# A change to a kernel

A Trainium2 kernel in raw Bass. Each change is traced through the code before it is run; then its result is given, and at the end why.

## The inputs

From the reference program:

~~~python
D_MODEL = 1024
BATCH = 1
SEQ = 512
DEPTH = 2
RET_HEADS = 4
RET_QK_DIM = 128
RET_V_DIM = 256
RET_QK_W = RET_HEADS * RET_QK_DIM
RET_V_W = RET_HEADS * RET_V_DIM
RET_CHUNK = 128
ROPE_BASE = 10000.0
POOL_WINDOWS = (2, 4, 8, 16)
POOL_GROUPS = 4
POOL_GROUP_DIM = D_MODEL // 8
POOL_W = POOL_GROUPS * POOL_GROUP_DIM
N_BRANCH = 2
IN_W = 2 * RET_QK_W + 2 * RET_V_W + POOL_W + N_BRANCH * D_MODEL
IN_SPLITS = (RET_QK_W, 2 * RET_QK_W, 2 * RET_QK_W + RET_V_W, 2 * RET_QK_W + 2 * RET_V_W,
             2 * RET_QK_W + 2 * RET_V_W + POOL_W, 2 * RET_QK_W + 2 * RET_V_W + POOL_W + D_MODEL)
N_EXPERTS = 16
N_GROUPS = 4
EXPERTS_PER_GROUP = N_EXPERTS // N_GROUPS
TOP_K = 2
D_EXPERT = D_MODEL // 2
MOE_BLOCK = 256
EPS = 1e-6
kernel_name = "hybrid_retention_pool_grouped_moe_adaln"
_drawn_inputs = setup_inputs
def setup_inputs(seed: int = 0) -> dict:
    key = jax.random.key(seed)
    ks = jax.random.split(key, 20)
    f32 = jnp.float32
    nrm = lambda k, shape, sc: jax.random.normal(k, shape, f32) * sc
    return {
        "x": nrm(ks[0], (BATCH, SEQ, D_MODEL), 1.0),
        "c": nrm(ks[1], (BATCH, D_MODEL), 1.0),
        "w_ada": nrm(ks[2], (DEPTH, D_MODEL, 6 * D_MODEL), 0.5 * D_MODEL ** -0.5),
        "b_ada": nrm(ks[3], (DEPTH, 6 * D_MODEL), 0.02),
        "norm1_g": 1.0 + nrm(ks[4], (DEPTH, D_MODEL), 0.02),
        "norm2_g": 1.0 + nrm(ks[5], (DEPTH, D_MODEL), 0.02),
        "w_in": nrm(ks[6], (DEPTH, D_MODEL, IN_W), D_MODEL ** -0.5),
        "w_ret_o": nrm(ks[7], (DEPTH, RET_V_W, D_MODEL), RET_V_W ** -0.5),
        "pool_w": nrm(ks[8], (DEPTH, POOL_GROUPS, POOL_GROUP_DIM, POOL_GROUP_DIM), POOL_GROUP_DIM ** -0.5),
        "pool_scale": 1.0 + nrm(ks[9], (DEPTH, POOL_W), 0.1),
        "w_pool_o": nrm(ks[10], (DEPTH, POOL_W, D_MODEL), POOL_W ** -0.5),
        "w_out": nrm(ks[11], (DEPTH, D_MODEL, D_MODEL), D_MODEL ** -0.5),
        "w_router": nrm(ks[12], (D_MODEL, N_EXPERTS), D_MODEL ** -0.5),
        "b_router": nrm(ks[13], (N_EXPERTS,), 0.01),
        "w_e_gate": nrm(ks[14], (DEPTH, N_EXPERTS, D_MODEL, D_EXPERT), D_MODEL ** -0.5),
        "w_e_up": nrm(ks[15], (DEPTH, N_EXPERTS, D_MODEL, D_EXPERT), D_MODEL ** -0.5),
        "w_e_down": nrm(ks[16], (DEPTH, N_EXPERTS, D_EXPERT, D_MODEL), D_EXPERT ** -0.5),
        "final_g": 1.0 + nrm(ks[17], (D_MODEL,), 0.02),
    }
def setup_inputs(seed=0):
    import zlib
    import numpy as np
    out = dict(_drawn_inputs(seed))
    spreads = {}
    factors = {}
    for name, (base, spread) in spreads.items():
        noise = np.random.default_rng([zlib.crc32(name.encode()), seed]).standard_normal(out[name].shape)
        drawn = base * np.exp(spread * noise) if base else spread * noise
        out[name] = __import__('jax').numpy.asarray(drawn.astype(out[name].dtype))
    for name, factor in factors.items():
        out[name] = (out[name] * factor).astype(out[name].dtype)
    return out
~~~

## The kernel

This version passes the check below. Parts that the changes do not touch are left out, as marked.

~~~python
from contextlib import ExitStack
import numpy as np
import concourse.bass as bass
from concourse import mybir
F32 = mybir.dt.float32
F32R = mybir.dt.float32r
I32 = mybir.dt.int32
ALU = mybir.AluOpType
ACT = mybir.ActivationFunctionType
AX = mybir.AxisListType.X
P = 128
D = 1024
T = 512
DEPTH = 2
NT = T // P
HEADS = 4
DK = 128
DV = 256
WINDOWS = (2, 4, 8, 16)
NE = 16
# ... lines 21 to 26 left out
GROUPS = [("q", 4), ("k", 4), ("v0", 4), ("v1", 4), ("u", 4), ("g0", 4), ("g1", 4), ("ap0", 4), ("ar0", 4),
          ("P0", 2), ("R0", 4), ("ap1", 4), ("P1", 2), ("ar1", 4), ("R1", 4), ("O0", 4), ("O1", 4)]
NAMES = [g for g, _ in GROUPS]
# ... lines 30 to 32 left out
NGROUP = len(GROUPS)
# ... lines 34 to 36 left out
NADA = 12
# ... lines 38 to 84 left out
CONST_AT = {}
NCONST = 0
for _name, _n in CONST_WIDTH:
    CONST_AT[_name] = (NCONST, _n)
# ... lines 89 to 128 left out
    both = np.stack([np.concatenate([cos, cos], 1), np.concatenate([-sin, sin], 1)])
    return np.ascontiguousarray(both.reshape(2, NT, P, DK).transpose(2, 0, 1, 3).astype(np.float32))
def build(nc, w, x_in, c_in, consts, rotary, ada_rows, pool_w, pool_scale, final_g, out):
    mod = nc.dram_tensor("mod_rows", (DEPTH * NADA, 512), F32, kind="Internal").ap()
# ... lines 133 to 137 left out
    with ExitStack() as ctx:
        def sem(name):
            return ctx.enter_context(nc.semaphore(name))
        at = (nc.sbuf_base + 63) // 64 * 64
        def region(kib):
            nonlocal at
            at += int(kib * 1024)
            return at - int(kib * 1024)
        def sb(name, shape, dtype, offset):
            return nc.alloc_sbuf_tensor_at(name, shape, dtype, offset=offset)
# ... lines 148 to 154 left out
        A = region(32)
# ... lines 156 to 195 left out
        h_nat = sb("h_nat", [P, 2, D], F32, Dr)
        h2 = [sb(f"h2_{t}", [P, D], F32, o) for t, o in enumerate((Dr, Dr + 4096, A, A + 4096))]
        hot0 = sb("hot0", [P, NT, P], F32, A + 28672)
        sig_ret = sb("sig_ret", [P, NT, 512], F32, Dr)
        xg = [sb(f"xg{s}", [P, D], F32, at_s) for s, at_s in enumerate((A, A + 4096, Dr, Dr + 4096))]
        shift_row = sb("shift_row", [P, D], F32, region(4))
        scale_row = sb("scale_row", [P, D], F32, region(4))
        gate_row = sb("gate_row", [P, D], F32, region(4))
        ada_acc = sb("ada_acc", [P, 2, 512], F32, region(4))
        ada_add = sb("ada_add", [P, 2, P], F32, region(1))
        ada_row = sb("ada_row", [P, P], F32, region(0.5))
        tmp = sb("tmp", [P, 2, 512], F32, region(4))
        const_at = region(-(-NCONST * 4 // 64) / 16)
        const = sb("const", [P, NCONST], F32, const_at)
        before_r = sb("before_r", [P, P], F32R, const_at + 4 * CONST_AT["before"][0])
        pw = sb("pw", [P, 4, P], F32, region(2))
        def small(name, n, dtype=F32):
            return sb(name, [P, n], dtype, region(((n * 4 + 63) // 64) * 64 / 1024))
        router_at = B + 8192
        def router_small(name, n, dtype=F32):
            nonlocal router_at
# ... lines 217 to 222 stand in the diff
        y_ss = small("y_ss", 16)
        y_std = small("y_std", 16)
        y_rs = small("y_rs", 16)
        x_ss = small("x_ss", 4)
        x_ss0 = small("x_ss0", 4)
        x_ms0 = small("x_ms0", 4)
        x_std = small("x_std", 4)
        x_rs = small("x_rs", 4)
# ... lines 231 to 236 left out
        lg_parts = router_small("lg_parts", T)
# ... lines 238 to 261 left out
        def k(name):
            o, n = CONST_AT[name]
            return const[:, o:o + n]
        ps = ctx.enter_context(nc.psum_tensor("ps", [P, 8, 512], F32))
        ident = k("ident")
# ... lines 267 to 272 left out
        acc_free = sem("acc_free")
        unit_ready = sem("unit_ready")
        unit_hi = sem("unit_hi")
        unit_free = sem("unit_free")
# ... lines 277 to 288 left out
        h_ready = sem("h_ready")
# ... lines 290 to 303 left out
        x_added = sem("x_added")
# ... lines 305 to 312 left out
        rope_landed = sem("rope_landed")
        pw_landed = sem("pw_landed")
# ... lines 315 to 321 stand in the diff
        max_off = sem("max_off")
        exp_done = sem("exp_done")
# ... lines 324 to 330 left out
        xgT_ready = sem("xgT_ready")
# ... lines 332 to 355 left out
        def acc_value(l, g, t):
            return l * (4 * NGROUP) + (4 * g + t + 1 + 4)
# ... lines 358 to 363 left out
        def _(sp):
            def load(piece, s, used):
# ... lines 366 to 369 left out
                sp.dma_start(raw[:, s], w[bass.ds(piece, 1)].rearrange("o p n -> (o p) n")).then_inc(landed[s], 16)
# ... lines 371 to 416 left out
        def _(act):
            act.sem_inc(state_ready, 3)
            act.dma_start(cond_raw[:], c_in).then_inc(c_landed, 16)
            act.dma_start(first_rows[:].rearrange("p a b n -> p (a b n)"),
                          ada_rows[0:4].rearrange("a n -> (a n)").unsqueeze(0)).then_inc(first_rows_landed, 16)
# ... lines 422 to 425 left out
            act.activation(ones_r[:], k("ones"), ACT.Copy)
            act.activation(spare[:], k("eps"), ACT.Sqrt)
            def hi(l, q, r):
                act.wait_ge(landed[r % RAW_SLOTS], land_value(l, r))
                act.wait_ge(w_used, l * PROD + (q + 1))
                act.activation(w_hi[:, q % W_SLOTS], raw[:, r % RAW_SLOTS], ACT.Copy).then_inc(w_hi_ready, 1)
# ... lines 432 to 436 left out
            def first_half_squares(t):
                act.activation(squares[:, 0:512], x[:, t, 0:512], ACT.Square, accum_out=x_ss0[:, t:t + 1])
# ... lines 439 to 459 stand in the diff
                act.activation(dst, ps[:, bank].rearrange("p (a b) -> p a b", a=4) if len(dst.shape) == 3 else ps[:, bank],
                               ACT.Copy, scale=scale).then_inc(unit_hi, 1)
# ... lines 462 to 464 left out
            def retention_head(l, h):
                for n in range(3):
                    i = 3 * h + n
                    act.wait_ge(kv_used, l * 12 + (i + 1 + 2))
                    act.activation(state[:, n], kv_sum[:, n], ACT.Copy, scale=GAMMA_C[h]).then_inc(state_ready, 1)
# ... lines 470 to 480 left out
            def acc_wait(l, g, t):
                if t < 3:
                    act.wait_ge(acc_ready, l * (3 * NGROUP) + (3 * g + t + 1))
                else:
                    act.wait_ge(w_used, w_done(l, LAST[NAMES[g]]))
            def read_group(l, g):
                name = NAMES[g]
                for t in range(NT):
                    if name == "k":
                        copy_rows(l, "k", t)
                    elif name in ("v0", "v1"):
# ... lines 492 to 497 left out
                        last.then_inc(acc_free, 1)
                    elif name == "u":
# ... lines 500 to 503 left out
                        act.activation(u[:, t], ps[:, t], ACT.Copy).then_inc(acc_free, 1)
# ... lines 505 to 508 left out
                    elif name in ("ap0", "ap1"):
                        acc_wait(l, g, t)
                        act.activation(merged[:, int(name[2]), t], ps[:, t], ACT.Sigmoid).then_inc(acc_free, 1)
                    elif name in ("ar0", "ar1"):
# ... lines 513 to 515 left out
                        act.activation(sig_ret[:, t], ps[:, t], ACT.Sigmoid).then_inc(acc_free, 1)
# ... lines 517 to 525 left out
            def copy_rows(l, name, t):
                g = NAMES.index(name)
                acc_wait(l, g, t)
                dst = (q_rot if name == "q" else k_rot)[:, t]
                act.activation(dst, ps[:, t], ACT.Copy).then_inc(acc_free, 1)
            def merged_high(l, b):
                act.wait_ge(merged_add, l * 8 + (b + 1))
                act.activation(hT_hi[:, b], merged[:, b // 4, b % 4], ACT.Copy).then_inc(merged_hi, 1)
            def during(l, name, j):
                if name == "q":
                    copy_rows(l, "q", j)
                elif name in ("v0", "v1"):
                    which, dst = ("q", qT) if name == "v0" else ("k", kT)
                    act.wait_ge(unit_ready, unit_value(l, which, j))
                    act.activation(dst[:, :, j * P:(j + 1) * P],
                                   ps[:, 4 + (UNIT0[which] + j) % 2].rearrange("p (a b) -> p a b", a=HEADS),
                                   ACT.Copy).then_inc(unit_free, 1)
# ... lines 543 to 552 left out
            def expert(l, e):
# ... lines 554 to 557 left out
                def hi_e(n):
# ... lines 559 to 565 left out
                    act.activation(w_hi[:, n % W_SLOTS], expert_piece(e, n), ACT.Copy).then_inc(w_hi_ready, 1)
# ... lines 567 to 569 left out
                def hidT(half):
                    act.wait_ge(hidT_ready, E * 2 + (half + 1))
                    act.activation(hidT_hi[:, 256 * half:256 * half + 256], ps[:, 6 + half, 0:256],
                                   ACT.Copy).then_inc(hidT_hi_ready, 1)
# ... lines 574 to 591 left out
            def gathered_hi(E, slot):
                for j in range(2):
                    act.wait_ge(xgT_ready, E * 2 + (j + 1 + 2))
                    act.activation(xgT_hi[:, slot, 512 * j:512 * j + 512], ps[:, 4 + j], ACT.Copy).then_inc(xgT_hi_ready, 1)
# ... lines 596 to 599 left out
            for t in range(NT):
                act.wait_ge(x_landed[t], 16)
                row_deviations(t)
                if t == 0:
                    act.wait_ge(first_sum, 3)
                    act.activation(shift_row[:, 512:1024], ps[:, 1], ACT.Copy).then_inc(first_copied, 1)
# ... lines 606 to 612 left out
            for l in range(DEPTH):
                if l:
                    for t in range(NT):
                        act.wait_ge(x_final, l * NT + (t + 1))
                        row_deviations(t)
                        norm_hi(l, "h1", t)
                for q in range(MIX):
                    g, j = piece_at(q)
                    during(l, NAMES[g], j)
                    if LAST[NAMES[g]] == q:
                        read_group(l, g)
                        misc(l, NAMES[g])
                    if q + W_SLOTS < MIX:
                        hi(l, q + W_SLOTS, RAW_OF_W[q + W_SLOTS])
                for t in range(NT):
# ... lines 628 to 640 stand in the diff
                for q in range(W_SLOTS):
                    hi(l, MIX + q, RAW_MIX + q)
# ... lines 643 to 672 left out
        def _(v):
            v.sem_inc(raw_used, 2 * RAW_SLOTS)
            v.sem_inc(y_copied, 1)
            v.sem_inc(acc_free, 4)
            v.sem_inc(unit_free, 2)
            v.sem_inc(kv_used, 2)
# ... lines 679 to 684 stand in the diff
            v.tensor_tensor(cond[:], cond[:], cond_raw[:], ALU.mult)
            v.drain()
            v.tensor_copy(cond_wide[:], cond[:].unsqueeze(2).broadcast_to([P, 8, P])).then_inc(cond_ready, 1)
# ... lines 688 to 717 left out
            for half in range(2):
# ... lines 719 to 722 left out
                cols = slice(512 * half, 512 * half + 512)
                v.scalar_tensor_tensor(scale_row[:, cols], ps[:, 2 + half], 1.0, scale_row[:, cols], ALU.add, ALU.mult)
# ... lines 725 to 728 left out
            def inverse_deviation(before, t):
                v.wait_ge(x_std_ready, before + (t + 1))
                v.reciprocal(x_rs[:, t:t + 1], x_std[:, t:t + 1])
                v.drain()
            def norm_tile(l, which, name, t):
                if t == 0 and (l or which):
                    v.wait_ge(norm_rows, l * 64 + 32 * which)
# ... lines 736 to 750 stand in the diff
            def norm_lo(l, name, t):
                for j in range(2):
                    unit_lo_half(l, name, 2 * t + j, hT_hi, hT_lo, t, j)
            def unit_lo_half(l, name, n, dst_hi, dst_lo, t, j):
                bank = 4 + (UNIT0[name] + n) % 2
                v.wait_ge(unit_hi, l * NSPLIT + (SPLIT0[name] + n + 1))
                where = (slice(None), slice(4 * j, 4 * j + 4), slice(t * P, (t + 1) * P))
                v.tensor_tensor(dst_lo[where], ps[:, bank].rearrange("p (a b) -> p a b", a=4), dst_hi[where],
                                ALU.subtract).then_inc(unit_free, 1)
            def acc_wait(l, g, t):
                if t < 3:
                    v.wait_ge(acc_ready, l * (3 * NGROUP) + (3 * g + t + 1))
                else:
                    v.wait_ge(w_used, w_done(l, LAST[NAMES[g]]))
            def read_group(l, g):
                name = NAMES[g]
                for t in range(NT):
                    if name in ("g0", "g1"):
# ... lines 769 to 771 left out
                        v.tensor_tensor(tmp[:, t % 2], tmp[:, t % 2], ps[:, t], ALU.mult).then_inc(acc_free, 1)
# ... lines 773 to 779 left out
                    elif name in ("P0", "P1"):
                        acc_wait(l, g, t)
                        v.wait_ge(acc_free, acc_value(l, NAMES.index("ap" + name[1]), t))
                        m = merged[:, int(name[1]), t]
                        v.tensor_tensor(m, m, ps[:, t], ALU.mult).then_inc(acc_free, 1)
                    elif name in ("R0", "R1"):
                        acc_wait(l, g, t)
                        v.wait_ge(acc_free, acc_value(l, NAMES.index("ar" + name[1]), t))
                        m = merged[:, int(name[1]), t]
                        v.tensor_tensor(sig_ret[:, t], sig_ret[:, t], ps[:, t], ALU.mult).then_inc(acc_free, 1)
                        v.drain()
                        v.tensor_tensor(m, m, sig_ret[:, t], ALU.add).then_inc(merged_add, 1)
            def read_output(l, half, t):
# ... lines 793 to 796 left out
                acc_wait(l, NGROUP - 2 + half, t)
                cols = slice(512 * half, 512 * half + 512)
                v.tensor_tensor(tmp[:, t % 2], ps[:, t], gate_row[:, cols], ALU.mult).then_inc(acc_free, 1)
                v.drain()
                v.tensor_tensor(x[:, t, cols], x[:, t, cols], tmp[:, t % 2], ALU.add).then_inc(x_added, 1)
            def retention_pair(l, h0):
                def mask(h):
                    v.wait_ge(score_ready, l * HEADS + (h + 1))
                    v.tensor_tensor(scores[:, h % 2].rearrange("p (n c) -> p n c", n=NT),
                                    ps[:, 4 + h % 2].rearrange("p (n c) -> p n c", n=NT),
                                    k("causal").unsqueeze(1).broadcast_to([P, NT, P]), ALU.mult).then_inc(score_masked, 1)
                def kv(h):
                    for n in range(3):
# ... lines 810 to 815 left out
                        else:
                            src = ps[:, 6, DV:2 * DV] if n == 1 else ps[:, 0, 0:DV]
                            v.scalar_tensor_tensor(kv_sum[:, n], kv_sum[:, n - 1], GAMMA_C[h], src, ALU.mult,
                                                   ALU.add).then_inc(kv_used, 1)
# ... lines 820 to 837 left out
            def rotary(l, name, t):
                if name == "q" and t == 0:
                    v.wait_ge(rope_landed, l * 16 + 16)
                v.wait_ge(acc_free, acc_value(l, NAMES.index(name), t))
                dst = (q_rot if name == "q" else k_rot)[:, t]
# ... lines 843 to 851 left out
                v.tensor_tensor(dst, dst, tmp[:, t % 2], ALU.add).then_inc(rot_done, 1)
# ... lines 853 to 855 left out
            def during(l, name, j):
# ... lines 857 to 874 left out
                elif name == "R1" and j < 2:
                    for b in (2 * j, 2 * j + 1):
                        merged_low(l, b)
            def misc(l, name):
                if name == "u":
                    retention_pair(l, 0)
                    for g in range(4):
                        v.wait_ge(unit_ready, unit_value(l, "mix", g))
                        v.tensor_copy(mixT[:, g], ps[:, 4 + (UNIT0["mix"] + g) % 2]).then_inc(unit_free, 1)
# ... lines 884 to 889 stand in the diff
            def ada_pieces(l, q):
                for a, j in ada_pieces_at(q):
# ... lines 892 to 900 left out
            def tt(dst, a, b, op):
                one = v.tensor_tensor(dst, a, b, op)
                v.drain()
                return one
# ... lines 905 to 910 left out
            def route_tokens(l):
                lg3 = lg[:].rearrange("p (t e) -> p t e", e=NE)
# ... lines 913 to 921 left out
                def wide(a, n=NE):
                    return a.unsqueeze(2).broadcast_to([P, NT, n])
                def first_largest(dst3, src3, biggest, n, rev):
                    tt(dst3, src3, wide(biggest, n), ALU.is_equal)
                    tt(dst3, dst3, rev.unsqueeze(1).broadcast_to([P, NT, n]), ALU.mult)
                    v.tensor_reduce(r1[:], dst3, AX, ALU.max)
# ... lines 928 to 935 stand in the diff
                v.wait_ge(exp_done, l + 1)
                v.tensor_tensor(pairs3[:, :, 0:3], pr4[:, :, 0:3], pr4[:, :, 1:4], ALU.add)
                v.tensor_tensor(pairs3[:, :, 3:5], pr4[:, :, 0:2], pr4[:, :, 2:4], ALU.add)
                tt(pairs3[:, :, 5:6], pr4[:, :, 0:1], pr4[:, :, 3:4], ALU.add)
# ... lines 940 to 944 left out
                group = s4b[:].unsqueeze(2).broadcast_to([P, NT * NG, 4])
                tt(rt4, pr4, group, ALU.mult)
# ... lines 947 to 954 left out
                v.tensor_tensor(chosen[:], hots[:, 0:64], hots[:, 64:128], ALU.add).then_inc(chosen_ready, 1)
                v.tensor_tensor(r1[:], top[:, 0:4], top[:, 4:8], ALU.add)
# ... lines 957 to 961 left out
                v.tensor_tensor(hotid[:].rearrange("p (s e) -> p s e", e=NE), hots[:].rearrange("p (s e) -> p s e", e=NE),
                                k("slotid").unsqueeze(2).broadcast_to([P, 2 * NT, NE]), ALU.mult)
                v.tensor_tensor(chosen_f[:], hots[:, 0:64], hots[:, 64:128], ALU.add)
                v.wait_ge(pos_ready, l + 1)
                v.tensor_copy(pos[:], ps[:, 7, 0:80])
                v.drain()
                for t in range(NT):
# ... lines 969 to 974 stand in the diff
                    for t in range(NT):
                        one = v.tensor_scalar(hot[:, j, t], k("iota"), posk[:, 4 * j + t:4 * j + t + 1], None, ALU.is_equal)
# ... lines 977 to 984 left out
                v.tensor_scalar(idx[:], ps[:, 6, 496:512], -1.0, None, ALU.add).then_inc(idx_ready, 1)
# ... lines 986 to 1029 left out
            def gathered_lo(E, slot, halves=(0, 1)):
                for j in halves:
                    v.wait_ge(xgT_hi_ready, E * 2 + (j + 1))
                    cols = slice(512 * j, 512 * j + 512)
                    v.tensor_tensor(xgT_lo[:, slot, cols], ps[:, 4 + j], xgT_hi[:, slot, cols],
                                    ALU.subtract).then_inc(xgT_lo_ready, 1)
            def expert(l, e):
# ... lines 1037 to 1048 left out
                def hidT(half):
                    v.wait_ge(hidT_hi_ready, E * 2 + (half + 1))
                    cols = slice(256 * half, 256 * half + 256)
                    v.tensor_tensor(hidT_lo[:, cols], ps[:, 6 + half, 0:256], hidT_hi[:, cols],
                                    ALU.subtract).then_inc(hidT_lo_ready, 1)
                def rows_out(before, half):
# ... lines 1055 to 1057 left out
                    cols = slice(512 * half, 512 * half + 512)
# ... lines 1059 to 1087 left out
            def combine(l, t, parts=(0, 1)):
# ... lines 1089 to 1092 left out
                if 1 in parts:
                    v.scalar_tensor_tensor(x[:, t], y_pair[:, t, 1], wts[:, 4 + t:5 + t], x[:, t], ALU.mult,
                                           ALU.add).then_inc(x_final, 1)
# ... lines 1096 to 1101 left out
            for l in range(DEPTH):
                if l == 0:
                    norm_tile(0, 0, "h1", 0)
# ... lines 1105 to 1109 left out
                        norm_tile(0, 0, "h1", t)
# ... lines 1111 to 1113 left out
                else:
                    combine(l - 1, 0)
                    combine(l - 1, 1, (0,))
                    norm_tile(l, 0, "h1", 0)
                    combine(l - 1, 1, (1,))
                    norm_lo(l, "h1", 0)
                    for t in range(1, NT):
                        norm_tile(l, 0, "h1", t)
                        if t + 1 < NT:
                            combine(l - 1, t + 1)
                        norm_lo(l, "h1", t)
                for q in range(LAST["O0"] + 1):
                    g, j = piece_at(q)
                    during(l, NAMES[g], j)
                    ada_pieces(l, q)
                    if LAST[NAMES[g]] == q:
                        read_group(l, g)
# ... lines 1131 to 1141 stand in the diff
                    if e == NE - 1:
                        before, count = overflow_blocks(v, l)
                    expert(l, e)
                with v.If(count > 0):
# ... lines 1146 to 1148 left out
                    with v.Fori(0, count) as slot:
                        b = slot + before
                        for j in range(2):
                            for t in range(NT):
                                one = v.tensor_scalar(o_hot[:, 4 * j + t], k("iota"), ov_base[:, 0:1],
                                                      slotf[:, 4 * j + t:4 * j + t + 1], ALU.add, ALU.is_equal)
                        v.drain()
                        v.tensor_scalar(ov_base[:], ov_base[:], float(CAP), None, ALU.add).then_inc(ov_step, 1)
                        v.wait_ge(ov_step, b * OV_STEPS + 2)
                        v.tensor_scalar(o_idx_any[:], ps[:, 6, 0:1], -1.0, 0.0, ALU.add, ALU.max)
                        v.tensor_scalar(o_idx[:], ps[:, 6, 0:1], -1.0, None, ALU.add).then_inc(ov_step, 1)
# ... lines 1160 to 1187 left out
        def _(pe):
            pe.sem_inc(w_used, W_SLOTS)
            pe.sem_inc(xgT_ready, 2)
# ... lines 1191 to 1194 left out
            def product(l, g, j, t):
# ... lines 1196 to 1201 left out
                if j == 0:
                    pe.wait_ge(acc_free, l * (4 * NGROUP) + (4 * g + t + 1))
                for i in range(2):
                    cols = slice(t * P, (t + 1) * P)
# ... lines 1206 to 1218 left out
            def group(l, g):
# ... lines 1220 to 1222 left out
                for j in range(n):
                    for t in range(NT):
# ... lines 1225 to 1232 left out
                        if name in ("v0", "v1") and t == 2:
                            which, src = ("q", q_rot) if name == "v0" else ("k", k_rot)
                            pe.wait_ge(rot_done, l * 8 + (4 * (which == "k") + j + 1))
                            transposes(l, which, j, src[:, j])
                        if (name, j, t) in Y_AT:
                            m = Y_AT[(name, j, t)]
                            half, tile = divmod(m, NT)
# ... lines 1240 to 1244 left out
                            pe.matmul(unit(l, "pw", m), pw[:, m], mixT[:, m], start=True, stop=True).then_inc(unit_ready, 1)
                        product(l, g, j, t)
# ... lines 1247 to 1255 stand in the diff
                return ps[:, 4 + (UNIT0[name] + n) % 2]
            def units_done(l, name):
                n = UNITS[name]
                pe.wait_ge(unit_free, l * NUNIT + (UNIT0[name] + n + 2))
            def transposes(l, name, n, src):
                bank = unit(l, name, n)
# ... lines 1262 to 1288 stand in the diff
                return pe.matmul(ps[:, 6, NE * t:NE * t + NE], lg_parts[:, t * P:(t + 1) * P], k("fold"), start=True, stop=True)
            def retention_pair(l, h0):
                def score(h):
                    for n in range(NT):
                        cols = slice(n * P, (n + 1) * P)
                        one = pe.matmul(ps[:, 4 + h % 2, cols], kT[:, h, cols], qT[:, h, cols], start=True, stop=True)
# ... lines 1295 to 1303 left out
                def y_tiles(h, part, bank):
                    if part == 0:
                        pe.wait_ge(score_masked, l * HEADS + (h + 1))
                    for n in (2 * part, 2 * part + 1):
                        dst = ps[:, bank, DV * (n % 2):DV * (n % 2) + DV]
# ... lines 1309 to 1316 left out
                pe.wait_ge(acc_free, acc_value(l, NAMES.index("u"), NT - 1))
# ... lines 1318 to 1334 left out
            def misc(l, name):
                if name == "u":
# ... lines 1337 to 1339 left out
                    for g in range(4):
                        bank = unit(l, "mix", g)
                        band = k("band")[:, g * (P + 16):(g + 1) * (P + 16)]
                        for t in range(NT):
                            src = u[:, t, g * P:(g + 1) * P]
                            if t == 0:
                                pe.matmul(bank[:, 0:16], src, k("diag0")[:, 16 * g:16 * g + 16], start=True, stop=False,
                                          skip_group_check=True)
                            a, b = 16 if t == 0 else 0, P if t == NT - 1 else P + 16
                            one = pe.matmul(bank[:, t * P + a:t * P + b], src, band[:, a:b], start=False, stop=t == NT - 1,
                                            skip_group_check=True)
                        one.then_inc(unit_ready, 1)
                    units_done(l, "mix")
# ... lines 1353 to 1365 stand in the diff
                    for t in range(NT):
                        one = pe.matmul(ps[:, 6, 496:512], hot[:, j, t], hotid[:, 64 * j + NE * t:64 * j + NE * t + NE],
                                        start=j == 0 and t == 0, stop=j == 1 and t == NT - 1)
                one.then_inc(idx_sum, 1)
            def gathered_transposes(l, e):
                turn = l * 3 + e // XG_SLOTS if e % XG_SLOTS == 0 else (l * NE + e) // XG_SLOTS + 1
                pe.wait_ge(gathered[e % XG_SLOTS], 16 * turn)
                for j in range(2):
                    for i in range(4):
                        c = (4 * j + i) * P
                        one = pe.transpose(ps[:, 4 + j, i * P:(i + 1) * P], xg[e % XG_SLOTS][:, c:c + P], ident)
                    one.then_inc(xgT_ready, 1)
# ... lines 1378 to 1439 left out
            def first_reduce(a):
                pe.wait_ge(first_mac, a // 2 + 1)
                pe.matmul(ps[:, a], k("ones"), ada_acc[:, a // 2], start=False, stop=True).then_inc(first_sum, 1)
# ... lines 1443 to 1452 left out
            first_reduce(1)
            first_reduce(3)
# ... lines 1455 to 1481 stand in the diff
                pe.matmul(ps[:, 7, 0:NE * NT], before_r[:], chosen[:], start=True, stop=False)
# ... lines 1483 to 1487 left out
                keep_busy(9)
                pe.wait_ge(acc_free, acc_value(l, NGROUP - 1, NT - 1))
                first_rows_selected(l)
                keep_busy(2)
# ... lines 1492 to 1529 left out
        def _(pool):
            pool.dma_start(const[:], consts).then_inc(consts_landed, 16)
# ... lines 1532 to 1539 left out
            def broadcast_rows(dst, first, semaphore):
                src = mod[bass.ds(first, 2)].rearrange("a n -> (a n)").unsqueeze(0).broadcast_to([P, D])
                pool.dma_start(dst[:], src).then_inc(semaphore, 16)
            def gather(l, e):
                pool.indirect_dma_start(xg[e % XG_SLOTS][:], None, h_rows, bass.IndirectOffsetOnAxis(ap=idx[:, e:e + 1], axis=0),
                                        bounds_check=2 * T - 1, oob_is_err=False).then_inc(gathered[e % XG_SLOTS], 16)
            def expert(l, e):
                E = l * NE + e
                if e + XG_SLOTS < NE:
                    pool.wait_ge(xgT_ready, E * 2 + 4)
                    gather(l, e + XG_SLOTS)
                pool.wait_ge(y_copied, E + 2)
                pool.indirect_dma_start(y_rows, bass.IndirectOffsetOnAxis(ap=idx[:, e:e + 1], axis=0), y_out[:, e % 2], None,
                                        bounds_check=2 * T - 1, oob_is_err=False).then_inc(row_stored[e % 2], 16)
            pool.wait_ge(ada_add_clear, 1)
            for l in range(DEPTH):
# ... lines 1556 to 1558 left out
                pool.dma_start(pw[:].rearrange("p g d -> p (g d)"), pool_w[bass.ds(l, 1)].rearrange("o p n -> (o p) n")).then_inc(pw_landed, 16)
                pool.dma_start(pscale[:], pool_scale[bass.ds(l, 1)].rearrange("o p n -> (o p) n")).then_inc(pw_landed, 16)
                pool.wait_ge(h_ready, l * 8 + 4)
# ... lines 1562 to 1564 left out
                for a in range(columns(l)):
# ... lines 1566 to 1571 left out
                    if a == 1:
# ... lines 1573 to 1575 left out
                        broadcast_rows(gate_row, l * NADA, gate_landed)
                    if a == 5:
                        for p in range(2):
                            pool.wait_ge(mod_stored[p], l * 96 + 48)
# ... lines 1580 to 1585 stand in the diff
                    pool.dma_start(x[:, 2 * half:2 * half + 2].rearrange("p t d -> p (t d)"),
                                   x_state[:, half * 2 * D:(half + 1) * 2 * D]).then_inc(x_back[half], 16)
                for t in range(NT):
                    pool.wait_ge(h_ready, l * 8 + (4 + t + 1))
                    apart(pool)
                    pool.dma_start(h_tiles[t], h2[t][:].unsqueeze(1).broadcast_to([P, 2, D])).then_inc(row_stored[t % 2], 16)
                pool.wait_ge(x_added, l * 8 + 8)
# ... lines 1593 to 1595 left out
                broadcast_rows(gate_row, l * NADA + 6, gate_landed)
                if l < DEPTH - 1:
                    broadcast_rows(shift_row, l * NADA + 8, norm_rows)
# ... lines 1599 to 1602 left out
                pool.wait_ge(xgT_ready, l * NE * 2 + 4)
# ... lines 1604 to 1611 left out
                with pool.If(count > 0):
# ... lines 1613 to 1615 left out
                    with pool.Fori(0, count) as slot:
# ... lines 1617 to 1629 left out
                        pool.indirect_dma_start(y_rows, bass.IndirectOffsetOnAxis(ap=o_idx[:, 0:1], axis=0), o_y[:], None,
                                                bounds_check=2 * T - 1, oob_is_err=False).then_inc(ov_y, 16)
# ... lines 1632 to 1635 left out
            pool.dma_start(scale_row[:], final_g.broadcast_to([P, D])).then_inc(norm_rows, 16)
            for p in range(2):
                pool.wait_ge(mod_stored[p], 16 * STORES[p])
def weight_stream(w_ada, w_in, w_ret_o, w_pool_o, w_out, w_gate, w_up, w_down):
# ... lines 1640 to 1648 left out
    for l in range(DEPTH):
# ... lines 1650 to 1661 left out
        for e in range(NE):
            for half in range(2):
                cols = slice(256 * half, 256 * half + 256)
# ... lines 1665 to 1714 left out
~~~

## The check

Each version is built for the chip and then run in the instruction-level simulator with its race detector on. The run must end, and the outputs must be finite and agree with the reference within bounds. A version can fail by a data race, a semaphore race, a deadlock, NaN or inf, wrong values, a read of memory that it has not written, or a refusal by the build. The simulator fills memory that was never written with NaN and refuses most reads of bytes that still belong to an earlier tile.

## Change 1, to the kernel above

~~~diff
--- before.py
+++ after.py
@@ -217,6 +217,10 @@
             router_at += (n * 4 + 63) // 64 * 64
             return sb(name, [P, n], dtype, router_at - (n * 4 + 63) // 64 * 64)
         pscale = small("pscale", 4)
+        norm_pack = sb("norm_pack", [16, P], F32, region(0.5))
+        wr_scaled = small("wr_scaled", 9 * NE)
+        wr_shift = small("wr_shift", 8 * NE)
+        lg_bias = small("lg_bias", NE)
         cond = small("cond", 8)
         cond_raw = small("cond_raw", 8)
         ones_r = small("ones_r", P, F32R)
@@ -315,7 +319,11 @@
         norm_rows = sem("norm_rows")
         gate_landed = sem("gate_landed")
         row_stored = [sem(f"row_stored{i}") for i in range(2)]
-        h_half = sem("h_half")
+        norm_pack_landed = sem("norm_pack_landed")
+        norm_cols_ready = sem("norm_cols_ready")
+        router_scaled = sem("router_scaled")
+        router_shift = sem("router_shift")
+        early_parts_copied = sem("early_parts_copied")
         logits_ready = sem("logits_ready")
         parts_ready = sem("parts_ready")
         parts_copied = sem("parts_copied")
@@ -439,21 +447,22 @@
                 act.drain()
                 act.activation(x_ms0[:, t:t + 1], x_ss0[:, t:t + 1], ACT.Identity, bias=k("eps"), scale=1.0 / D)
                 act.drain()
-            def second_half_deviation(t):
+            def second_half_squares(t):
                 act.activation(squares[:, 512:1024], x[:, t, 512:1024], ACT.Square, accum_out=x_ss[:, t:t + 1])
                 act.drain()
+            def full_deviation(t):
                 act.activation(x_std[:, t:t + 1], x_ss[:, t:t + 1], ACT.Sqrt, bias=x_ms0[:, t:t + 1],
                                scale=1.0 / D).then_inc(x_std_ready, 1)
-            def second_norm_copy(l, t):
-                for j in range(2):
+            def x_copy(l, t, halves=(0, 1)):
+                for j in halves:
                     n = 2 * t + j
                     act.wait_ge(unit_ready, unit_value(l, "h2", n))
                     act.activation(hT[:, 4 * j:4 * j + 4, t * P:(t + 1) * P],
                                    ps[:, 4 + (UNIT0["h2"] + n) % 2].rearrange("p (a b) -> p a b", a=4),
                                    ACT.Copy).then_inc(unit_free, 1)
-            def parts_copy(l, t0, t1):
-                act.wait_ge(parts_ready, l * 2 + (1 if t0 == 0 else 2))
-                act.activation(lg_parts[:, t0 * P:t1 * P], ps[:, 7, t0 * P:t1 * P], ACT.Copy).then_inc(parts_copied, 1)
+            def last_parts_copy(l):
+                act.wait_ge(parts_ready, l * 2 + 2)
+                act.activation(lg_parts[:, 3 * P:T], ps[:, 7, 3 * P:T], ACT.Copy).then_inc(parts_copied, 1)
             def unit_hi_half(l, name, n, dst, scale=1.0):
                 act.wait_ge(unit_ready, unit_value(l, name, n))
                 bank = 4 + (UNIT0[name] + n) % 2
@@ -628,13 +637,16 @@
                     act.wait_ge(x_added, l * 8 + (t + 1))
                     first_half_squares(t)
                 for t in range(NT):
+                    if t == NT - 1:
+                        x_copy(l, t, [0])
                     act.wait_ge(x_added, l * 8 + (4 + t + 1))
-                    second_half_deviation(t)
-                    if t >= 1:
-                        second_norm_copy(l, t - 1)
-                parts_copy(l, 0, 3)
-                second_norm_copy(l, 3)
-                parts_copy(l, 3, 4)
+                    second_half_squares(t)
+                    if t == NT - 1:
+                        x_copy(l, t, [1])
+                    full_deviation(t)
+                    if t < NT - 1:
+                        x_copy(l, t)
+                last_parts_copy(l)
                 act.activation(spare[:], k("eps"), ACT.Exp)
                 act.wait_ge(max_off, l + 1)
                 act.activation(probs[:], lg[:], ACT.Exp).then_inc(exp_done, 1)
@@ -679,6 +691,7 @@
             v.sem_inc(y_read, 2)
             v.sem_inc(gated, 2)
             v.memset(ov_range_f[:], 0.0)
+            v.memset(wr_scaled[:], 0.0)
             v.memset(ada_add[:], 0.0).then_inc(ada_add_clear, 1)
             v.wait_ge(cond_sig, 1)
             v.drain()
@@ -736,15 +749,8 @@
                 if t >= 2 and which == 0:
                     v.wait_ge(unit_ready, unit_value(l, name, 2 * (t - 2) + 1))
                 h = h2[t] if which else h_nat[:, t % 2]
-                inverse_deviation(l * 8 + 4 * which, t)
-                if which == 1 and t == NT - 1:
-                    for half in range(2):
-                        cols = slice(512 * half, 512 * half + 512)
-                        v.scalar_tensor_tensor(h[:, cols], x[:, t, cols], x_rs[:, t:t + 1], scale_row[:, cols],
-                                               ALU.mult, ALU.mult)
-                        v.drain()
-                        v.tensor_tensor(h[:, cols], h[:, cols], shift_row[:, cols], ALU.add).then_inc(h_ready if half else h_half, 1)
-                    return
+                if which == 0 or t < NT - 1:
+                    inverse_deviation(l * 8 + 4 * which, t)
                 v.scalar_tensor_tensor(h[:, 0:D], x[:, t], x_rs[:, t:t + 1], scale_row[:], ALU.mult, ALU.mult)
                 v.drain()
                 v.tensor_tensor(h[:, 0:D], h[:, 0:D], shift_row[:], ALU.add).then_inc(h_ready, 1)
@@ -884,6 +890,16 @@
                     retention_pair(l, 2)
                     head_scales(l, 0)
                     head_scales(l, 1)
+                elif name == "ap1":
+                    v.wait_ge(norm_cols_ready, l + 1)
+                    wr3 = k("wr").rearrange("p (i e) -> p i e", e=NE)
+                    v.tensor_tensor(wr_scaled[:, 0:8 * NE].rearrange("p (i e) -> p i e", e=NE), wr3,
+                                    ps[:, 6, 104:112].unsqueeze(2).broadcast_to([P, 8, NE]), ALU.mult)
+                    shifted = wr_shift[:].rearrange("p (i e) -> p i e", e=NE)
+                    tt(shifted, wr3, ps[:, 6, 96:104].unsqueeze(2).broadcast_to([P, 8, NE]), ALU.mult)
+                    for n in (4, 2):
+                        tt(shifted[:, 0:n], shifted[:, 0:n], shifted[:, n:2 * n], ALU.add)
+                    v.tensor_tensor(shifted[:, 0], shifted[:, 0], shifted[:, 1], ALU.add).then_inc(router_scaled, 1)
                 elif name == "R1":
                     for b in range(4, 8):
                         merged_low(l, b)
@@ -928,8 +944,8 @@
                     v.drain()
                     tt(dst3, dst3, wide(r1[:], n), ALU.is_equal)
                 v.wait_ge(logits_ready, l + 1)
-                tt(lg3, ps[:, 6, 0:64].rearrange("p (t e) -> p t e", e=NE),
-                   k("br").unsqueeze(1).broadcast_to([P, NT, NE]), ALU.add)
+                tt(lg3, ps[:, 6, 0:64].rearrange("p (t e) -> p t e", e=NE), wide(x_rs[:]), ALU.mult)
+                tt(lg3, lg3, lg_bias[:].unsqueeze(1).broadcast_to([P, NT, NE]), ALU.add)
                 v.tensor_reduce(r1[:], lg3, AX, ALU.max)
                 v.drain()
                 v.tensor_tensor(lg3, lg3, wide(r1[:]), ALU.subtract).then_inc(max_off, 1)
@@ -969,6 +985,7 @@
                     one = v.tensor_scalar(hot0[:, t], k("iota"), pos[:, NE * t:NE * t + 1], chosen_f[:, NE * t:NE * t + 1],
                                           ALU.is_equal, ALU.mult)
                 one.then_inc(hot0_ready, 1)
+                norm_tile(l, 1, "h2", NT - 1)
                 both_chosen(posk, pos[:, 0:64])
                 lo(l, MIX, RAW_MIX)
                 for j in range(2):
@@ -1131,11 +1148,17 @@
                         if NAMES[g] == "O0":
                             for t in range(NT):
                                 read_output(l, 0, t)
+                            v.wait_ge(router_shift, l + 1)
+                            v.tensor_tensor(lg_bias[:], ps[:, 6, 80:96], k("br"), ALU.add)
                         misc(l, NAMES[g])
                     lo(l, q + W_SLOTS, RAW_OF_W[q + W_SLOTS])
                 for t in range(NT):
                     read_output(l, 1, t)
-                    norm_tile(l, 1, "h2", t)
+                    if t < NT - 1:
+                        norm_tile(l, 1, "h2", t)
+                v.wait_ge(parts_ready, l * 2 + 1)
+                v.tensor_copy(lg_parts[:, 0:3 * P], ps[:, 7, 0:3 * P]).then_inc(early_parts_copied, 1)
+                inverse_deviation(l * 8 + 4, NT - 1)
                 route_tokens(l)
                 v.wait_ge(gate_landed, l * 32 + 32)
                 for e in range(NE):
@@ -1247,9 +1270,11 @@
             def group_tile(l, g, t):
                 for j in range(GROUPS[g][1]):
                     if g == 0 and t < NT - 1 and j == 2:
-                        norm_transposes(l, 0, "h1", t + 1)
-                    if g == NGROUP - 1 and t >= 2 and j == 2:
-                        norm_transposes(l, 1, "h2", t - 2)
+                        norm_transposes(l, t + 1)
+                    if g == NGROUP - 1 and t >= 1 and j == 2:
+                        x_transposes(l, t - 1)
+                    if g == NGROUP - 1 and t == NT - 1 and j == 3:
+                        x_transposes(l, t, [0])
                     product(l, g, j, t)
             def unit(l, name, n):
                 pe.wait_ge(unit_free, l * NUNIT + (UNIT0[name] + n + 1))
@@ -1262,27 +1287,23 @@
                 for i in range(4):
                     one = pe.transpose(bank[:, i * P:(i + 1) * P], src[:, i * P:(i + 1) * P], ident)
                 one.then_inc(unit_ready, 1)
-            def norm_transposes(l, which, name, t):
-                if which == 0 or t < NT - 1:
-                    pe.wait_ge(h_ready, l * 8 + (4 * which + t + 1))
+            def norm_transposes(l, t):
+                pe.wait_ge(h_ready, l * 8 + (t + 1))
                 for j in range(2):
-                    if which == 1 and t == NT - 1:
-                        if j == 0:
-                            pe.wait_ge(h_half, l + 1)
-                        else:
-                            pe.wait_ge(h_ready, l * 8 + (4 + t + 1))
-                    h = h2[t] if which else h_nat[:, t % 2]
-                    transposes(l, name, 2 * t + j, h[:, 512 * j:512 * j + 512])
+                    transposes(l, "h1", 2 * t + j, h_nat[:, t % 2, 512 * j:512 * j + 512])
+            def x_transposes(l, t, halves=(0, 1)):
+                for j in halves:
+                    pe.wait_ge(x_added, l * 8 + (4 * j + t + 1))
+                    transposes(l, "h2", 2 * t + j, x[:, t, 512 * j:512 * j + 512])
             def keep_busy(n):
                 for _ in range(n):
                     pe.matmul(ps[:, 0], ones_r[:], ones_r[:].unsqueeze(1).broadcast_to([P, 4, P]), start=True, stop=True)
             def router_parts(l, t0, t1):
-                at_wr = CONST_AT["wr"][0]
                 for i in range(8):
                     if i % 4 == 0:
                         pe.wait_ge(unit_free, unit_value(l, "h2", 2 * (t1 - 1) + i // 4) + 2)
                     quadrant = slice(32 * (i % 4), 32 * (i % 4) + 32)
-                    one = pe.matmul(ps[quadrant, 7, t0 * P:t1 * P], const[:, at_wr + NE * i:at_wr + NE * i + 32],
+                    one = pe.matmul(ps[quadrant, 7, t0 * P:t1 * P], wr_scaled[:, NE * i:NE * i + 32],
                                     hT[:, i, t0 * P:t1 * P], start=i < 4, stop=i >= 4)
                 one.then_inc(parts_ready, 1)
             def router_logits(l, t):
@@ -1353,13 +1374,14 @@
                     retention_pair(l, 2)
             def first_rows_selected(l):
                 pe.wait_ge(hot0_ready, l + 1)
-                for j in range(2):
-                    for i in range(4):
-                        c = (4 * j + i) * P
-                        for t in range(NT):
-                            one = pe.matmul(ps[:, 4 + j, i * P:(i + 1) * P], h2[t][:, c:c + P], hot0[:, t], start=t == 0,
-                                            stop=t == NT - 1)
-                    one.then_inc(xgT_ready, 1)
+                for t in range(NT):
+                    pe.wait_ge(h_ready, l * 8 + (4 + t + 1))
+                    for c in range(8):
+                        j, i = divmod(c, 4)
+                        one = pe.matmul(ps[:, 4 + j, i * P:(i + 1) * P], h2[t][:, c * P:(c + 1) * P], hot0[:, t],
+                                        start=t == 0 and i == 0, stop=t == NT - 1, skip_group_check=True)
+                        if t == NT - 1 and i == 3:
+                            one.then_inc(xgT_ready, 1)
             def row_ids(l):
                 pe.wait_ge(hot_ready, l + 1)
                 for j in range(2):
@@ -1455,27 +1477,31 @@
             apart(pe)
             for l in range(DEPTH):
                 pe.wait_ge(y_copied, l * NE + 1)
-                norm_transposes(l, 0, "h1", 0)
+                norm_transposes(l, 0)
                 for t in range(NT):
                     pe.wait_ge(unit_free, unit_value(l, "h1", 2 * t + 1) + 2)
                     group_tile(l, 0, t)
                 for g in range(1, NGROUP - 1):
+                    if NAMES[g] == "ap1":
+                        pe.wait_ge(norm_pack_landed, l * 16 + 16)
+                        pe.transpose(ps[:, 6, 96:112], norm_pack[:], ident[0:16, 0:16]).then_inc(norm_cols_ready, 1)
+                    if NAMES[g] == "O0":
+                        pe.wait_ge(router_scaled, l + 1)
+                        pe.matmul(ps[:, 6, 80:96], k("ones"), wr_shift[:, 0:NE], start=True, stop=True).then_inc(router_shift, 1)
                     group(l, g)
                     misc(l, NAMES[g])
                 for t in range(NT):
                     group_tile(l, NGROUP - 1, t)
                 pe.wait_ge(ada_row_ready, l * NADA + columns(l))
-                norm_transposes(l, 1, "h2", 2)
+                router_parts(l, 0, 3)
+                x_transposes(l, NT - 1, [1])
                 pe.wait_ge(acc_free, acc_value(l, NGROUP - 1, 0))
                 keep_busy(3)
-                router_parts(l, 0, 3)
-                keep_busy(2)
-                norm_transposes(l, 1, "h2", 3)
                 router_parts(l, 3, 4)
-                pe.wait_ge(parts_copied, l * 2 + 1)
+                pe.wait_ge(early_parts_copied, l + 1)
                 for t in range(3):
                     router_logits(l, t)
-                pe.wait_ge(parts_copied, l * 2 + 2)
+                pe.wait_ge(parts_copied, l + 1)
                 router_logits(l, 3).then_inc(logits_ready, 1)
                 keep_busy(29)
                 pe.wait_ge(chosen_ready, l + 1)
@@ -1580,6 +1606,8 @@
                         apart(pool)
                         broadcast_rows(shift_row, l * NADA + 2, norm_rows)
                         broadcast_rows(scale_row, l * NADA + 4, norm_rows)
+                        pool.dma_start(norm_pack[:], mod[bass.ds(l * NADA + 2, 4)].rearrange("a (i p) -> (a i) p", p=P)
+                                       ).then_inc(norm_pack_landed, 16)
                 for half in range(2):
                     pool.wait_ge(merged_ready, l * 8 + (4 * half + 4))
                     apart(pool)
~~~

### Trace

1. Hunks in order.
- SBUF: `norm_pack` [16,128], `wr_scaled` 144 columns, `wr_shift` 128, `lg_bias` 16; growth 512+576+512+64 = 1664 bytes.
- Semaphores: `h_half` goes; five come.
- ACT: `second_half_squares`, `full_deviation`, `x_copy` (h2 units to `hT`), `last_parts_copy` (bank 7, columns 384:512).
- DVE: zeroing of `wr_scaled`; `norm_tile` loses its split tail; `misc("ap1")` scales the router from bank 6; logits take `x_rs` and `lg_bias`; tile 3's `norm_tile` moves behind `hot0_ready`; DVE copies bank 7, columns 0:384.
- PE: raw x is transposed instead of h2; `first_rows_selected` is reordered; a transpose and a matmul go to bank 6; the tail is reordered.
- Pool: one DMA into `norm_pack`.

2. `norm_pack`. Source `mod[bass.ds(l * NADA + 2, 4)]`: four rows of 512, split by p=128, give 16 rows; 0..7 shift, 8..15 scale, matching the two row broadcasts above it. The transpose puts shift in 96:104 and scale in 104:112, as DVE reads them. The stores of rows 0..5 are covered by `mod_stored[p], l * 96 + 48` (three stores of 16 per parity). The PE wait is 16, then 32. Layer 1's DMA follows `h_ready` 12, which DVE raises after consuming layer 0's columns, so the overwrite is ordered.

3. Could PE wait at ap1 for an ada column that it computes later? ap1 starts at q=42 (nine groups of 4, then 2, then 4). `ada_pieces_at(q)` takes no layer, so the spacing is common to both layers. Twelve columns over the 60 steps of that DVE loop would finish column 5 near q=30. The table itself is left out; the printed lines show no cycle.

4. Router scaling. `wr_scaled` columns 0:128 are written each layer and 128:144 stay zero, so the i=7 slice 112:144 is fully written. The fold of `shifted` runs 8→4→2 through `tt`, each with a drain, then 2→1 raises `router_scaled`. The drains cover the earlier `wr_scaled` write too. PE waits for `router_scaled` at O0, before the shift matmul and well before `router_parts`. Each DVE instruction has only one PSUM input, which is legal.

5. Bank 6 neighbours. DVE reads 96:112, then raises `router_scaled`; PE's next printed write, 80:96, waits for it. DVE reads 80:96 after `router_shift`; PE's next printed write, the logits in 0:64, waits for `early_parts_copied`, later in DVE order. Each handover in bank 6 is closed by a semaphore.

6. Does O1 deadlock? At tile 1, j=2, PE transposes x tile 0, needing `x_added` l*8+1 and +5; +5 follows tile 0's product. At tile 3, j=2 needs +7. At j=3, unit 6 needs +4 and unit 4's buffer back, which ACT frees in `x_copy(l, 2)` after +7. None needs tile 3's own sum. ACT takes unit 6 before waiting for +8; unit 7 is transposed after the group. DVE's `norm_tile` 1 needs ACT past `x_copy(l, 0)`, which PE supplies in tile 1. The order advances.

7. Logit values. x·(scale·W), times `x_rs`, plus shift·W, plus `br`, is the former expression. `x_rs` column 3 comes from `inverse_deviation(l * 8 + 4, NT - 1)` before `route_tokens`; the later `norm_tile` skips that step. `lg_bias` has drains between write and use.

8. Late h2 tile 3. Could `shift_row` be replaced before it is read? Pool passes the h_ready loop up to l*8+8 before the next layer's broadcast, so no. `first_rows_selected` waits for `hot0_ready` and each tile's `h_ready`. `start` only at t=0, i=0 clears the bank's bits once; i=1..3 overwrite clear bits and t=1..3 add. The Trainium skill allows this for groups on disjoint columns. Banks 4 and 5 each signal at t=3, i=3: two increments, as before.

9. Removed order in the tail. Formerly ACT ran `parts_copy(l, 0, 3)`, then `second_norm_copy(l, 3)`, and `router_parts(l, 3, 4)` waited for the `unit_free` of that later copy. So the bank 7 read of 0:384 finished before PE wrote bank 7 again.
Now DVE does the read: `v.wait_ge(parts_ready, l * 2 + 1)` and `v.tensor_copy(lg_parts[:, 0:3 * P], ps[:, 7, 0:3 * P])`. PE after `parts_ready` runs `x_transposes(l, NT - 1, [1])`, `acc_free` for tile 0, `keep_busy(3)`, `router_parts(l, 3, 4)`, and only then `early_parts_copied`.

10. Does another wait order that pair? In layer 0, `router_parts(l, 3, 4)` waits for `unit_free` of units 6 and 7, both freed by ACT `x_copy`. ACT unit 7 waits for `x_added` 8, which DVE raises in `read_output(l, 1, 3)`, before its bank 7 copy. `acc_free` for tile 0 is older still. No printed wait takes an increment from the copy or anything after it. PE may write 384:512 of bank 7, in all four quadrants, while DVE reads 0:384 of the same bank and partitions. The bytes are disjoint, but the Trainium skill's PSUM page says two engines on one bank and quadrant collide whatever the address, and asks for a guard by bank.

11. Would timing hide it? The copy is 120+384 cycles at 0.96 GHz, about 0.53 µs. PE has four transposes and three filler matmuls first, so the copy probably ends earlier. That is not an ordering. ACT's `last_parts_copy` of 384:512 is likewise unordered with the DVE read, though later.

12. Space cannot be totalled, and overlays of `hT` and A are left out. The ranked fault is the DVE read of bank 7 against PE's second `router_parts`, unordered in each layer. Values, counts and liveness hold in the printed lines. The forecast is a PSUM bank race; the doubt is whether the detector judges by bank and by order, or by bytes or actual overlap.

Verdict before the run: it fails with a data race (chance of passing: 42 in 100).

### Result

The version failed with a data race.

~~~text
PsumBankConflict: PSUM bank conflict (core 0): PE WRITE(ps) and the earlier DVE READ(ps) both use PSUM bank 7, partitions 0-31, and nothing orders them: the earlier instruction is DVE instruction #389 and engine PE is only synchronized with DVE instructions through #388.
Prior Instruction I-5017 : DVE TensorCopy wait:S[parts_ready]>=1 out=[dt.float32@lg_parts_136_set:[[512, 128], [1, 384]]] in=[dt.float32@ps_set+3584:[[4096, 128], [1, 384]]]  update:S[early_parts_copied]++1
Current Instruction I-9673 :  PE Matmult wait:S[unit_free]>=41 out=[dt.float32@ps_set+3968:[[4096, 32], [1, 128]]] in=[dt.float32@hT_54_set+384:[[4096, 128], [1, 128]], dt.float32@wr_scaled_116_set:[[144, 128], [1, 32]]] start_tensor_calc=True stop_tensor_calc=False tile_size=(128, 32) tile_position=(0, 0) 
~~~

## Trying a fix

Steps 9 and 10 found it: DVE instruction 389 is the `lg_parts` copy at `parts_ready` 1, and the PE matmul at `unit_free` 41 opens `router_parts(l, 3, 4)` in bank 7. That group needs `early_parts_copied` before it; this also orders ACT's later read.

~~~diff
--- before.py
+++ after.py
@@ -1498,6 +1498,6 @@
                 pe.wait_ge(acc_free, acc_value(l, NGROUP - 1, 0))
                 keep_busy(3)
+                pe.wait_ge(early_parts_copied, l + 1)
                 router_parts(l, 3, 4)
-                pe.wait_ge(early_parts_copied, l + 1)
                 for t in range(3):
                     router_logits(l, t)
~~~

The bank 7 writes now follow the DVE copy in both layers. The copy needs only `router_parts(l, 0, 3)`, issued earlier, and residual and norm work that never waits for the second group, so no cycle forms. ACT's read waits for the second `parts_ready` and is ordered behind the copy. Counts and space stay as they were. The doubt is an overlay or a layer 1 fault behind left-out lines, or a routing choice shifted by rounding. Chance of passing: 84 in 100.

The patched version passed the check.

The run confirms that the wait before `router_parts(l, 3, 4)` removes the bank 7 conflict and that no cycle or wrong value results; the patched version was not run on a chip. The patch cures the fault. It gives up only the overlap of that group with the DVE copy. Another place, not tried, is ACT, at the cost of the move to DVE: an early read would have to stand ahead of its unit 6 copy. Ahead of the unit 7 copy alone is too late, since the first four matmuls of `router_parts(l, 3, 4)` wait only for unit 6 to be freed, and `x_transposes(l, NT - 1, [1])` waits only for `x_added` and unit 5.

## Why change 1 failed

The rule that decides the case is that two engines on one PSUM bank and quadrant need an order whatever the columns. It comes from the Trainium skill's PSUM page and agrees with the message. That page measured collisions between a TensorE write and a VectorE read on disjoint columns too, so a chip would be harmed if the two overlapped in time; not run.

Before change 1, ACT's queue order protected these lines, as step 9 says.

The trace in hindsight. The forecast was right. Steps 9 and 10 decided it: the removed ACT order, then each wait before the second `router_parts` shown to be older than the copy.

Step 3's "column 5 near q=30" is a guess over a left-out table; the patched version's run ended, so no cycle came of it. Step 5's bank 6 verdict covers only printed handovers from ap1 on.

The result settles step 12's doubt: the checker judges by bank and order, since 0:384 and 384:512 share no bytes. It shows one pair only; "unordered in each layer" follows from the code, but the failing run stopped before layer 1. Step 11's second pair, `last_parts_copy` against the DVE read, is unreported; in the patched version it is ordered through the second `parts_ready`.

To carry over. When a PSUM read moves to another engine, find which wait of the next writer of that bank and quadrant was carried by the old reader's queue order, and check that a wait before that write still covers the new reader, even if the columns are disjoint.
